# A change to a kernel

A Trainium2 kernel in Tile. Each change is traced through the code before it is run; then its result is given, and at the end why.

## The inputs

From the reference program:

~~~python
D_MODEL = 4096
BATCH = 1
SEQ = 256
DEPTH = 1
MIX_WIDTH = D_MODEL
CONV_WIDTH = MIX_WIDTH // 2
ATTN_WIDTH = MIX_WIDTH - CONV_WIDTH
HEAD_DIM = 128
N_Q_HEADS = ATTN_WIDTH // HEAD_DIM
N_KV_HEADS = max(1, N_Q_HEADS // 4)
GQA_GROUP = N_Q_HEADS // N_KV_HEADS
KV_WIDTH = N_KV_HEADS * HEAD_DIM
WINDOW = 128
BLOCK = 128
DN_ALPHA = (2.0 * DEPTH) ** 0.25
DN_BETA = (8.0 * DEPTH) ** -0.25
LN_EPS = 1e-5
NEG_INF = -1e30
OFF_CB = 0
OFF_CC = OFF_CB + CONV_WIDTH
OFF_CH = OFF_CC + CONV_WIDTH
OFF_CZ = OFF_CH + CONV_WIDTH
OFF_Q = OFF_CZ + CONV_WIDTH
OFF_K = OFF_Q + ATTN_WIDTH
OFF_V = OFF_K + KV_WIDTH
OFF_AZ = OFF_V + KV_WIDTH
PROJ_WIDTH = OFF_AZ + ATTN_WIDTH
kernel_name = "hybrid_shortconv_swa_deepnorm_encoder"
_drawn_inputs = setup_inputs
def setup_inputs(seed: int = 0) -> dict:
    key = jax.random.key(seed)
    ks = jax.random.split(key, 10)
    x = jax.random.normal(ks[0], (BATCH, SEQ, D_MODEL), jnp.float32)
    emb_ln_g = 1.0 + 0.02 * jax.random.normal(ks[1], (D_MODEL,), jnp.float32)
    emb_ln_b = 0.02 * jax.random.normal(ks[2], (D_MODEL,), jnp.float32)
    col_scale = (jnp.ones((PROJ_WIDTH,), jnp.float32)
                 .at[OFF_CH:OFF_CZ].set(DN_BETA)
                 .at[OFF_V:OFF_AZ].set(DN_BETA))
    w_in = (jax.random.normal(ks[3], (DEPTH, D_MODEL, PROJ_WIDTH), jnp.float32)
            * (D_MODEL ** -0.5) * col_scale)
    conv_w = jax.random.normal(ks[4], (DEPTH, 3, CONV_WIDTH), jnp.float32) * (3.0 ** -0.5)
    sink = 0.5 * jax.random.normal(ks[5], (DEPTH, N_Q_HEADS), jnp.float32)
    w_out = (jax.random.normal(ks[6], (DEPTH, MIX_WIDTH, D_MODEL), jnp.float32)
             * (MIX_WIDTH ** -0.5) * DN_BETA)
    ln_g = 1.0 + 0.02 * jax.random.normal(ks[7], (DEPTH, D_MODEL), jnp.float32)
    ln_b = 0.02 * jax.random.normal(ks[8], (DEPTH, D_MODEL), jnp.float32)
    return {"x": x, "emb_ln_g": emb_ln_g, "emb_ln_b": emb_ln_b, "w_in": w_in,
            "conv_w": conv_w, "sink": sink, "w_out": w_out, "ln_g": ln_g, "ln_b": ln_b}
def setup_inputs(seed=0):
    import zlib
    import numpy as np
    out = dict(_drawn_inputs(seed))
    spreads = {}
    factors = {'emb_ln_g': 2.707, 'emb_ln_b': 2.752, 'sink': 64.0, 'ln_g': 7.968, 'ln_b': 7.991}
    for name, (base, spread) in spreads.items():
        noise = np.random.default_rng([zlib.crc32(name.encode()), seed]).standard_normal(out[name].shape)
        drawn = base * np.exp(spread * noise) if base else spread * noise
        out[name] = __import__('jax').numpy.asarray(drawn.astype(out[name].dtype))
    for name, factor in factors.items():
        out[name] = (out[name] * factor).astype(out[name].dtype)
    return out
~~~

## The kernel

This version passes the check below.

~~~python
import math
from contextlib import ExitStack
import concourse.bass as bass
import concourse.tile as tile
from concourse import mybir
from concourse._compat import with_exitstack
F32 = mybir.dt.float32
F32R = mybir.dt.float32r
AF = mybir.ActivationFunctionType
ALU = mybir.AluOpType
AX = mybir.AxisListType
P = 128
D = 4096
S = 256
KT = D // P
HEADS = 16
GROUP = 4
CONV_T = 16
WINDOW = 128
LN_EPS = 1e-5
ALPHA = 2.0 ** 0.25
NEG = -1e32
HK = KT // 2
PIECE = HK * P
CHUNKS = [512] * 7 + [256] * 2
Y_ORDER = list(range(16, 32)) + list(range(16))
C_CB, C_CC, C_CH, C_CZ, C_Q, C_K, C_V, C_AZ = 0, 4, 8, 12, 16, 20, 21, 22
NG = HEADS // GROUP
W = 512
PK = PIECE // W
NPC = KT // PK
IN_ORDER = [C_K, C_V]
for _g in range(NG):
    IN_ORDER += [C_AZ + _g, C_Q + _g]
for _c in range(NG):
    IN_ORDER += [C_CC + _c, C_CH + _c, C_CZ + _c, C_CB + _c]
NS = 6
HW = W // 2
HT = S // 2
S_FIRST = IN_ORDER.index(C_CZ)
S_LAST = len(IN_ORDER) - 2
S_UNITS = "s S s S S s S s S S s".split()
def units(ci):
    if not S_FIRST <= ci <= S_LAST:
        return [("in", ci, q) for q in range(NPC)]
    q, p, us = 2 * NS // PK, 0, []
    for u in S_UNITS:
        if u == "s":
            us.append(("in", ci, q))
            q += 1
        else:
            us.append(("pair", ci, p))
            p += 1
    assert q == NPC and p == NS
    return us
IN_STEPS = [u for ci in range(len(IN_ORDER)) for u in units(ci)]
IN_PIECES = [u[1:] for u in IN_STEPS if u[0] == "in"]
IN_PAIRS = [u[1:] for u in IN_STEPS if u[0] == "pair"]
N_IN = len(IN_STEPS)
@with_exitstack
def encoder_kernel(ctx: ExitStack, tc: tile.TileContext, x, emb_g, emb_b, wi, ws, conv_w, sink, wo, ln_g, ln_b, out):
    nc = tc.nc
    PSUM = bass.MemoryType.PSUM
    const = ctx.enter_context(tc.tile_pool(name="const", bufs=1))
    wpool = ctx.enter_context(tc.tile_pool(name="wpool", bufs=3))
    small = ctx.enter_context(tc.tile_pool(name="small", bufs=4))
    ps_acc = ctx.enter_context(tc.tile_pool(name="ps_acc", bufs=4, space=PSUM))
    pps = ExitStack()
    ps_att = pps.enter_context(tc.tile_pool(name="ps_att", bufs=4, space=PSUM))
    ps_p = None
    dram = ctx.enter_context(tc.tile_pool(name="dram", bufs=1, space=bass.MemoryType.DRAM))
    yd = [dram.tile([P, GROUP, S], F32, name=f"yd{q}") for q in range(NPC - 1)]
    ctx.enter_context(tc.manual_schedule())
    steps = list(IN_STEPS)
    chunks = []
    c0 = 0
    for w in CHUNKS:
        pk = PIECE // w
        chunks.append((c0, w, pk, len(steps)))
        for q in range(KT // pk):
            steps.append(("out", c0 * KT // PIECE, q))
        c0 += w
    raw, wh, wl = {}, {}, {}
    def load(j, to=None):
        if j >= len(steps):
            return
        kind, a, b = steps[j]
        if kind == "pair":
            to = raw[j] = pc.tile([P, PIECE], F32, name="praw", bufs=3)
            nc.sync.dma_start(out=to[:, 0:4 * HW], in_=ws[IN_PAIRS.index((a, b))])
        else:
            if to is None:
                to = raw[j] = wpool.tile([P, PIECE], F32, name="wraw")
            nc.sync.dma_start(out=to, in_=wi[IN_PIECES.index((a, b))] if kind == "in" else wo[a + b])
    def sums(j):
        if j >= len(steps) or steps[j][0] != "pair":
            return
        r = raw[j].rearrange("p (b w) -> p b w", w=HW)
        nc.vector.tensor_tensor(r[:, 4:6, :], r[:, 1:3, :], r[:, 0:1, :].to_broadcast([P, 2, HW]), op=ALU.add)
        nc.vector.tensor_tensor(r[:, 6, :], r[:, 5, :], r[:, 1, :], op=ALU.add)
        nc.vector.tensor_tensor(r[:, 7, :], r[:, 6, :], r[:, 3, :], op=ALU.add)
    def part(j, t):
        return t[:, HW:] if steps[j][0] == "pair" else t
    def split_hi(j):
        over = j == len(steps) - 1
        wh[j] = wpool.tile([P, PIECE], F32R, name="whi", tag="wraw" if over else "whi")
        nc.scalar.activation(part(j, wh[j]), part(j, raw[j]), AF.Copy)
    def split_lo(j):
        over = j == len(steps) - 1
        wl[j] = wpool.tile([P, PIECE], F32R, name="wlo", tag="wraw" if over else "wlo")
        nc.vector.tensor_tensor(part(j, wl[j]), part(j, raw.pop(j)), part(j, wh[j]).bitcast(F32), op=ALU.subtract)
    def split(j):
        if j < len(steps):
            split_hi(j)
            split_lo(j)
    ident = const.tile([P, P], F32, name="ident")
    nc.gpsimd.memset(ident, 1.0)
    nc.gpsimd.affine_select(ident, ident, pattern=[[1, P]], base=0, channel_multiplier=-1,
                            compare_op=ALU.is_equal, fill=0.0)
    g_c = const.tile([P, KT], F32, name="g_c")
    b_c = const.tile([P, KT], F32, name="b_c")
    cw = const.tile([P, CONV_T, 3], F32, name="cw")
    sk = const.tile([P, HEADS], F32, name="sk")
    xT = const.tile([P, KT, 2 * S], F32R, name="xT")
    musd = const.tile([P, 2, 4], F32, name="musd")
    eps_t = const.tile([P, 1], F32, name="eps_t")
    nc.vector.memset(eps_t, LN_EPS)
    acc = {}
    def mm(j):
        _, ci, q = steps[j]
        hi, lo = wh.pop(j), wl.pop(j)
        first = j == 0 or steps[j - 1][1] != ci
        last = j == N_IN - 1 or steps[j + 1][1] != ci
        for k in range(PK):
            kt = q * PK + k
            for i in range(2):
                if first and k == 0:
                    acc[ci, i] = ps_acc.tile([P, W], F32, name="acc")
                a = acc[ci, i]
                xh, xl = xT[:, kt, i * P:(i + 1) * P], xT[:, kt, S + i * P:S + (i + 1) * P]
                hk, lk = hi[:, k * W:(k + 1) * W], lo[:, k * W:(k + 1) * W]
                nc.tensor.matmul(a, xh, hk, start=(first and k == 0), stop=False)
                nc.tensor.matmul(a, xh, lk, start=False, stop=False)
                nc.tensor.matmul(a, xl, hk, start=False, stop=(last and k == PK - 1))
    pacc, SC = {}, None
    def mm_pair(j):
        _, ci, p = steps[j]
        hi, lo = (t.pop(j).rearrange("p (b w) -> p b w", w=HW) for t in (wh, wl))
        if p == 0:
            for k in range(2):
                pacc[ci, k] = ps_p.tile([P, 2, HW], F32, name="pacc")
        a, b = 2 * p, 2 * p + 1
        x = lambda kt, i: (xT[:, kt, i * HT:(i + 1) * HT], xT[:, kt, S + i * HT:S + (i + 1) * HT])
        sc = lambda k: (SC[:, p, 0, k, :], SC[:, p, 1, k, :])
        p0, p1, c0, c1 = pacc[ci, 0], pacc[ci, 1], acc[ci, 0], acc[ci, 1]
        for (ah, al), w, o, opens, closes in (
                (x(a, 0), 2, p0[:, 0, :], True, False), (x(b, 0), 3, c0[:, 0:HW], False, False),
                (sc(3), 1, c0[:, HW:W], False, False), (x(b, 1), 7, c1[:, 0:HW], False, False),
                (sc(0), 5, p1[:, 1, :], True, False), (sc(1), 6, p0[:, 1, :], False, True),
                (sc(2), 4, p1[:, 0, :], False, True)):
            nc.tensor.matmul(o, ah, hi[:, w, :], start=(opens and p == 0), stop=False)
            nc.tensor.matmul(o, ah, lo[:, w, :], start=False, stop=False)
            nc.tensor.matmul(o, al, hi[:, w, :], start=False, stop=(closes and p == NS - 1))
    def small_chain(dst, w):
        sd = small.tile([P, w], F32, name="sd")
        nc.scalar.activation(sd, dst[:, :, 1], AF.Sqrt, bias=eps_t)
        v = small.tile([P, w], F32, name="v")
        nc.vector.tensor_scalar(v, dst[:, :, 1], LN_EPS, -0.5, op0=ALU.add, op1=ALU.mult)
        y0 = small.tile([P, w], F32, name="y0")
        nc.vector.reciprocal(y0, sd)
        t = small.tile([P, w], F32, name="t")
        nc.vector.tensor_tensor(t, y0, y0, op=ALU.mult)
        nc.vector.tensor_tensor(t, t, v, op=ALU.mult)
        nc.vector.scalar_tensor_tensor(dst[:, :, 2], t, 1.5, y0, op0=ALU.add, op1=ALU.mult)
        nc.vector.scalar_tensor_tensor(dst[:, :, 3], dst[:, :, 0], -1.0, dst[:, :, 2], op0=ALU.mult, op1=ALU.mult)
    with tc.tile_pool(name="pro", bufs=1) as pro:
        warm = small.tile([P, 1], F32, name="sd")
        nc.scalar.activation(warm, eps_t, AF.Sqrt)
        xs = [pro.tile([P, D], F32, name=f"x{i}") for i in range(2)]
        hT = pro.tile([P, KT, S], F32, name="hT")
        def x_load(i):
            for c0, c1 in ((0, 1024), (1024, 2048), (2048, 3072), (3072, 3584), (3584, 4096)):
                nc.sync.dma_start(out=xs[i][:, c0:c1], in_=x[i * P:(i + 1) * P, c0:c1])
        first = [wpool.tile([P, PIECE], F32, name=f"first{j}", tag="whi") for j in range(2)]
        x_load(0)
        nc.sync.dma_start(out=g_c, in_=emb_g)
        nc.sync.dma_start(out=b_c, in_=emb_b)
        load(0, first[0])
        load(1, first[1])
        x_load(1)
        for j in range(2, 4):
            load(j)
        nc.sync.dma_start(out=cw, in_=conv_w)
        nc.sync.dma_start(out=sk, in_=bass.AP(tensor=sink.tensor, offset=sink.offset, ap=[[0, P], [1, HEADS]]))
        load(4)
        NQ = KT // 4
        st = [pro.tile([P, NQ, 6], F32, name=f"st{i}") for i in range(2)]
        def stats(i, c):
            nc.vector.bn_stats(st[i][:, c, :], xs[i][:, c * 512:(c + 1) * 512])
        def stats_end(i):
            nc.vector.bn_aggr(musd[:, i, 0:2], st[i])
            small_chain(musd[:, i:i + 1, :], 1)
        def norm(i, q):
            sl = slice(q * 512, (q + 1) * 512)
            nc.vector.tensor_scalar(xs[i][:, sl], xs[i][:, sl], musd[:, i, 0:1], musd[:, i, 2:3],
                                    op0=ALU.subtract, op1=ALU.mult)
        def transp(i, q, pool, name):
            pt = pool.tile([P, 4, P], F32, name=name)
            for k in range(4):
                kt = q * 4 + k
                nc.tensor.transpose(pt[:, k, :], xs[i][:, kt * P:(kt + 1) * P], ident)
            return pt
        def turned1(i, q, pt):
            for k in range(4):
                kt = q * 4 + k
                nc.scalar.activation(hT[:, kt, i * P:(i + 1) * P], pt[:, k, :], AF.Identity, scale=g_c[:, kt:kt + 1],
                                     bias=b_c[:, kt:kt + 1])
        pair = {}
        def transp2(q, tiles=(0, 1)):
            for half in range(2):
                if tiles[0] == 0:
                    pair[q, half] = ps_att.tile([P, 2, S], F32, name="att")
                for k in range(2):
                    kt = q * 4 + half * 2 + k
                    for i in tiles:
                        nc.tensor.transpose(pair[q, half][:, k, i * P:(i + 1) * P], xs[i][:, kt * P:(kt + 1) * P],
                                            ident)
        def turned2(q):
            for half in range(2):
                pt = pair.pop((q, half))
                for k in range(2):
                    kt = q * 4 + half * 2 + k
                    nc.scalar.activation(hT[:, kt, :], pt[:, k, :], AF.Identity, scale=g_c[:, kt:kt + 1],
                                         bias=b_c[:, kt:kt + 1])
        for i in range(2):
            acc[0, i] = ps_acc.tile([P, W], F32, name="acc")
        def first_mm(q, i):
            for k in range(PK):
                kt = q * PK + k
                nc.tensor.matmul(acc[0, i], hT[:, kt, i * P:(i + 1) * P], first[q][:, k * W:(k + 1) * W],
                                 start=(kt == 0), stop=False)
        def x_split(q):
            sl = slice(q * 4, q * 4 + 4)
            nc.vector.tensor_copy(xT[:, sl, 0:S], hT[:, sl, :])
            nc.vector.tensor_tensor(xT[:, sl, S:2 * S], hT[:, sl, :], xT[:, sl, 0:S].bitcast(F32), op=ALU.subtract)
        for c in range(NQ):
            stats(0, c)
        stats_end(0)
        wu = ps_att.tile([P, 512], F32, name="att")
        for _ in range(2):
            nc.tensor.matmul(wu, ident, xs[0][:, 3072:3584], start=True, stop=True)
        t0 = []
        for q in range(2):
            norm(0, q)
            t0.append(transp(0, q, ps_att, "att"))
        for q in range(2):
            turned1(0, q, t0[q])
            first_mm(q, 0)
        for q in range(2, NQ):
            norm(0, q)
        for c in range(NQ):
            stats(1, c)
        transp2(2, (0,))
        transp2(3, (0,))
        stats_end(1)
        split_hi(2)
        for q in range(NQ):
            norm(1, q)
        t1 = [transp(1, q, ps_acc, "acc") for q in range(2)]
        transp2(2, (1,))
        turned1(1, 0, t1[0])
        first_mm(0, 1)
        transp2(3, (1,))
        turned1(1, 1, t1[1])
        first_mm(1, 1)
        turned2(2)
        split_lo(2)
        load(5)
        x_split(2)
        turned2(3)
        x_split(3)
        split(3)
        load(6)
        transp2(4)
        mm(2)
        turned2(4)
        x_split(4)
        split(4)
        load(7)
        transp2(5)
        mm(3)
        turned2(5)
        x_split(5)
        split(5)
        load(8)
        transp2(6)
        mm(4)
        turned2(6)
        x_split(6)
        split(6)
        load(9)
        transp2(7)
        mm(5)
        turned2(7)
        x_split(7)
        split(7)
        load(10)
        mm(6)
        split(8)
        load(11)
        x_split(0)
        split(9)
        load(12)
        x_split(1)
    n_pro = 7
    tab = const.tile([P, 2, S], F32, name="tab")
    ph = ExitStack()
    pa = ph.enter_context(tc.tile_pool(name="pa", bufs=1))
    def build_tab():
        ti = pa.tile([P, 2, S], F32, name="ti", tag="s")
        nc.gpsimd.iota(ti, pattern=[[-P, 2], [1, S]], base=0, channel_multiplier=-1,
                       allow_small_or_imprecise_dtypes=True)
        tf = pa.tile([P, 2, S], F32, name="tf", tag="p", bufs=3)
        nc.vector.tensor_scalar(tf, ti, -1.0, None, op0=ALU.mult)
        nc.vector.tensor_tensor(tf, tf, ti, op=ALU.max)
        nc.vector.tensor_scalar(ti, tf, float(WINDOW), NEG, op0=ALU.is_gt, op1=ALU.mult)
        nc.vector.tensor_tensor(tab, ti, tf, op=ALU.subtract)
    def token_tile(pool, name, ci, func, scale=1.0):
        t = pool.tile([P, 2, W], F32, name=name, tag="tm")
        for i in range(2):
            nc.scalar.activation(t[:, i, :], acc.pop((ci, i)), func, scale=scale)
        return t
    def turned(t):
        banks = []
        for b in range(2):
            ps = ps_att.tile([P, 2, S], F32, name="att")
            for c in range(2):
                for i in range(2):
                    nc.tensor.transpose(ps[:, c, i * P:(i + 1) * P], t[:, i, (2 * b + c) * P:(2 * b + c + 1) * P], ident)
            banks.append(ps)
        return banks
    def halves(hi, lo, src):
        nc.scalar.activation(hi, src, AF.Copy)
        nc.vector.tensor_tensor(lo, src, hi.bitcast(F32), op=ALU.subtract)
    st_ = {}
    kT = pa.tile([P, NG, 2, S], F32R, name="kT")
    v = pa.tile([P, 2, 2, W], F32R, name="v")
    def end_k(ci, g):
        st_["k"] = token_tile(pa, "k", ci, AF.Copy)
    def k_turn(g):
        for b, ps in enumerate(turned(st_.pop("k"))):
            halves(kT[:, 2 * b:2 * b + 2, 0, :], kT[:, 2 * b:2 * b + 2, 1, :], ps)
    def end_v(ci, g):
        for i in range(2):
            halves(v[:, i, 0, :], v[:, i, 1, :], acc.pop((ci, i)))
    def end_z(ci, g):
        st_["z"] = token_tile(pa, "z", ci, AF.Silu)
    def z_turn(g):
        zT = st_["zT"] = pa.tile([P, GROUP, S], F32, name="zT")
        for b, ps in enumerate(turned(st_.pop("z"))):
            nc.scalar.activation(zT[:, 2 * b:2 * b + 2, :], ps, AF.Copy)
    def end_q(ci, g):
        st_["q"] = token_tile(pa, "q", ci, AF.Copy, P ** -0.5)
    def q_turn(g):
        for b, ps in enumerate(turned(st_.pop("q"))):
            q = st_["q", b] = pa.tile([P, 2, 2, S], F32R, name="qhl", bufs=2)
            halves(q[:, 0, :, :], q[:, 1, :, :], ps)
    def scores(h):
        g, a = h // GROUP, h % 2
        q = st_["q", h % GROUP // 2]
        s_ps = ps_att.tile([P, 2, S], F32, name="att")
        for b in range(2):
            o = s_ps[:, b, :]
            qh, ql = q[:, 0, a, b * P:(b + 1) * P], q[:, 1, a, b * P:(b + 1) * P]
            nc.tensor.matmul(o, qh, kT[:, g, 0, :], start=True, stop=False)
            nc.tensor.matmul(o, qh, kT[:, g, 1, :], start=False, stop=False)
            nc.tensor.matmul(o, ql, kT[:, g, 0, :], start=False, stop=True)
        slope = 2.0 ** (-8.0 * (h + 1) / HEADS)
        s = pa.tile([P, 2, S], F32, name="s")
        nc.vector.scalar_tensor_tensor(s, tab, slope, s_ps, op0=ALU.mult, op1=ALU.add)
        m = small.tile([P, 2], F32, name="m")
        nc.vector.tensor_reduce(m, s, axis=AX.X, op=ALU.max)
        nm = small.tile([P, 2], F32, name="nm")
        nc.vector.tensor_scalar(nm, m, sk[:, h:h + 1], -1.0, op0=ALU.max, op1=ALU.mult)
        p = pa.tile([P, 2, S], F32, name="p", bufs=3)
        den = small.tile([P, 2], F32, name="den")
        es = small.tile([P, 2], F32, name="es")
        for b in range(2):
            nc.scalar.activation(p[:, b, :], s[:, b, :], AF.Exp, bias=nm[:, b:b + 1], accum_out=den[:, b:b + 1])
        nc.scalar.activation(es, nm, AF.Exp, bias=sk[:, h:h + 1])
        nc.vector.tensor_tensor(den, den, es, op=ALU.add)
        rd = small.tile([P, 2], F32, name="rd")
        nc.vector.reciprocal(rd, den)
        for b in range(2):
            nc.vector.tensor_scalar(p[:, b, :], p[:, b, :], rd[:, b:b + 1], None, op0=ALU.mult)
        st_["p", h] = p
    def p_tr(h):
        p = st_.pop(("p", h))
        t_ps = ps_att.tile([P, 2, S], F32, name="att")
        for kb in range(2):
            for b in range(2):
                nc.tensor.transpose(t_ps[:, kb, b * P:(b + 1) * P], p[:, b, kb * P:(kb + 1) * P], ident)
        t = st_["pT", h] = pa.tile([P, 2, 2, S], F32R, name="pT", bufs=2)
        halves(t[:, 0, :, :], t[:, 1, :, :], t_ps)
    def pv(h):
        t, g = st_.pop(("pT", h)), h // GROUP
        o_ps = ps_att.tile([P, S], F32, name="att")
        for kb in range(2):
            vh, vl = v[:, kb, 0, g * P:(g + 1) * P], v[:, kb, 1, g * P:(g + 1) * P]
            nc.tensor.matmul(o_ps, vh, t[:, 0, kb, :], start=(kb == 0), stop=False)
            nc.tensor.matmul(o_ps, vh, t[:, 1, kb, :], start=False, stop=False)
            nc.tensor.matmul(o_ps, vl, t[:, 0, kb, :], start=False, stop=(kb == 1))
        if h % GROUP == 0:
            st_["ya"] = pa.tile([P, GROUP, S], F32, name="ya")
        nc.vector.tensor_tensor(st_["ya"][:, h % GROUP, :], o_ps, st_["zT"][:, h % GROUP, :], op=ALU.mult)
        if h % GROUP == GROUP - 1:
            nc.sync.dma_start(out=yd[g], in_=st_["ya"])
    pc = None
    def open_pc():
        nonlocal pc, SC, ps_att, ps_p
        ph.close()
        pc = ph.enter_context(tc.tile_pool(name="pc", bufs=1))
        SC = pc.tile([P, NS, 2, 4, HT], F32R, name="SC")
        pps.close()
        ps_att = pps.enter_context(tc.tile_pool(name="ps_att2", bufs=2, space=PSUM))
        ps_p = pps.enter_context(tc.tile_pool(name="ps_p", bufs=2, space=PSUM))
    def x_sums(q):
        sl = slice(4 * q, 4 * q + 4)
        xf = pc.tile([P, 2, 2, S], F32, name="xf", tag="ug")
        nc.vector.tensor_tensor(xf.rearrange("p r k t -> p (r k) t"), xT[:, sl, 0:S].bitcast(F32),
                                xT[:, sl, S:2 * S].bitcast(F32), op=ALU.add)
        a11, a12, a21, a22 = (xf[:, :, k, i * HT:(i + 1) * HT] for i in range(2) for k in range(2))
        s = pc.tile([P, 2, 4, HT], F32, name="s", tag="t")
        for k, o0, o1, op in ((0, a21, a22, ALU.subtract), (1, s[:, :, 0, :], a11, ALU.subtract),
                              (2, a11, a21, ALU.subtract), (3, a12, s[:, :, 1, :], ALU.add)):
            nc.vector.tensor_tensor(s[:, :, k, :], o0, o1, op=op)
        for r in range(2):
            halves(SC[:, 2 * q + r, 0, :, :], SC[:, 2 * q + r, 1, :, :], s[:, r, :, :])
    def pair_sums(ci):
        e = st_["e", ci] = pc.tile([P, 2, 2, HW], F32, name="e")
        p0, p1 = (pacc.pop((ci, k)) for k in range(2))
        nc.scalar.activation(e[:, 0, 0, :], p0[:, 0, :], AF.Copy)
        u = e[:, 1, 0, :]
        nc.vector.tensor_tensor(u, e[:, 0, 0, :], p0[:, 1, :], op=ALU.add)
        nc.vector.tensor_tensor(e[:, 0, 1, :], p1[:, 1, :], u, op=ALU.subtract)
        nc.vector.tensor_tensor(u, u, p1[:, 0, :], op=ALU.add)
        nc.vector.tensor_tensor(e[:, 1, 1, :], p1[:, 1, :], e[:, 1, 0, :], op=ALU.subtract)
    def whole(t, ci):
        e = st_.pop(("e", ci))
        for i in range(2):
            nc.vector.tensor_tensor(t[:, i, :], acc.pop((ci, i)), e[:, i, :, :].rearrange("p b w -> p (b w)"),
                                    op=ALU.add)
    def conv_tile(name, ci, func):
        if ("e", ci) not in st_:
            return token_tile(pc, name, ci, func)
        t = pc.tile([P, 2, W], F32, name=name, tag="tm")
        whole(t, ci)
        if func is not AF.Copy:
            nc.scalar.activation(t, t, func)
        return t
    def product(name, ci, t):
        u = pc.tile([P, 2, W], F32, name=name, tag="ug")
        if ("e", ci) in st_:
            whole(u, ci)
            nc.vector.tensor_tensor(u, u, t, op=ALU.mult)
        else:
            for i in range(2):
                nc.vector.tensor_tensor(u[:, i, :], acc.pop((ci, i)), t[:, i, :], op=ALU.mult)
        return u
    def end_cc(ci, c):
        st_["c"] = conv_tile("cc", ci, AF.Copy)
    def end_ch(ci, c):
        st_["u"] = product("u", ci, st_["c"])
    def conv(c):
        t = st_["t"] = pc.tile([P, 4, S], F32, name="t")
        for b, ps in enumerate(turned(st_.pop("u"))):
            for a in range(2):
                k, d, u = 4 * c + 2 * b + a, t[:, 2 * b + a, :], ps[:, a, :]
                nc.scalar.activation(d, u, AF.Identity, scale=cw[:, k, 1:2])
                nc.vector.scalar_tensor_tensor(d[:, 1:S], u[:, 0:S - 1], cw[:, k, 0:1], d[:, 1:S],
                                               op0=ALU.mult, op1=ALU.add)
                nc.vector.scalar_tensor_tensor(d[:, 0:S - 1], u[:, 1:S], cw[:, k, 2:3], d[:, 0:S - 1],
                                               op0=ALU.mult, op1=ALU.add)
    def end_cz(ci, c):
        st_["s"] = conv_tile("sz", ci, AF.Silu)
    def end_cb(ci, c):
        st_["g"] = product("g", ci, st_["s"])
    def gate(c):
        y = st_["yc"] = st_["t"]
        for b, ps in enumerate(turned(st_.pop("g"))):
            nc.vector.tensor_tensor(y[:, 2 * b:2 * b + 2, :], ps, y[:, 2 * b:2 * b + 2, :], op=ALU.mult)
        if c < NG - 1:
            nc.sync.dma_start(out=yd[NG + c], in_=y)
    def y_load(q):
        t = st_["y", q] = pc.tile([P, GROUP, S], F32, name="yl", tag="praw", bufs=3)
        nc.sync.dma_start(out=t, in_=yd[q])
    def y_split(q):
        y = st_.pop(("y", q)) if q < NPC - 1 else st_.pop("yc")
        d = xT[:, 4 * q:4 * q + 4, :]
        halves(d[:, :, 0:S], d[:, :, S:2 * S], y)
    build_tab()
    later = {}
    def at(j, fn, *a):
        later.setdefault(j, []).append((fn, a))
    ENDS = [(C_AZ, end_z), (C_V, end_v), (C_K, end_k), (C_Q, end_q), (C_CZ, end_cz), (C_CH, end_ch), (C_CC, end_cc),
            (C_CB, end_cb)]
    def chunk_end(j, ci):
        c0, fn = next((c, f) for c, f in ENDS if IN_ORDER[ci] >= c)
        g = IN_ORDER[ci] - c0
        fn(ci, g)
        turn = {end_z: z_turn, end_k: k_turn, end_q: q_turn, end_ch: conv, end_cb: gate}.get(fn)
        if turn:
            at(j + 1 + (S_FIRST <= ci <= S_LAST), turn, g)
        if fn is end_q:
            h = g * GROUP
            for t, f, a in ((2, scores, 0), (2, scores, 1), (3, scores, 2), (4, p_tr, 0), (4, p_tr, 1), (4, scores, 3),
                            (5, pv, 0), (5, p_tr, 2), (6, pv, 1), (6, p_tr, 3), (7, pv, 2), (8, pv, 3)):
                at(j + t, f, h + a)
    c_ch0 = IN_ORDER.index(C_CH)
    nxt = n_pro + 6
    for j in range(n_pro, N_IN):
        kind, ci, q = steps[j]
        mm_pair(j) if kind == "pair" else mm(j)
        for fn, a in later.pop(j, []):
            fn(*a)
        if ci == len(IN_ORDER) - 1:
            if q < NPC - 1:
                y_load(q)
            if q:
                y_split(q - 1)
        if kind == "pair" and q == NS - 1:
            at(j + 1, pair_sums, ci)
        if ci == c_ch0 and q in (1, 3, 5):
            x_sums(q // 2)
        if steps[j + 1][1] != ci or j == N_IN - 1:
            if ci == c_ch0 - 1:
                open_pc()
            if S_FIRST <= ci <= S_LAST:
                at(j + 1, chunk_end, j + 1, ci)
            else:
                chunk_end(j, ci)
        while nxt <= j + (7 if S_FIRST <= steps[min(nxt, N_IN - 1)][1] <= S_LAST else 6):
            load(nxt)
            nxt += 1
        sums(j + 4)
        split(j + 3)
    ncs = len(chunks)
    res = {}
    p2 = R = st2 = ms2 = rows = t5 = lhs5 = None
    def bcast(src, a, n):
        return bass.AP(tensor=src.tensor, offset=src.offset + a, ap=[[0, P], [1, n]])
    emb_gr, emb_br = ctx_rows["g"], ctx_rows["b"]
    def open_p2():
        nonlocal p2, R, st2, ms2, rows, t5, lhs5, ps_att
        ph.close()
        pps.close()
        ps_att = ctx.enter_context(tc.tile_pool(name="ps_att3", bufs=4, space=PSUM))
        p2 = ctx.enter_context(tc.tile_pool(name="p2", bufs=1))
        R = p2.tile([P, 2, D], F32, name="R")
        st2 = [p2.tile([P, ncs, 6], F32, name=f"s2{i}") for i in range(2)]
        ms2 = p2.tile([P, 2, 4], F32, name="ms2")
        rows = p2.tile([P, D], F32R, name="rows")
        t5 = p2.tile([P, 2, P], F32, name="t5")
        nc.vector.memset(t5, 0.0)
        nc.vector.memset(t5[:, :, 3:5], 1.0)
        lhs5 = p2.tile([P, 2, P], F32R, name="lhs5")
    def build_rows():
        for src, slots_h, slot_l in ((ln_g, (0, 1), 2), (ln_b, (3,), 4)):
            w = p2.tile([KT, P], F32, name="lnw")
            nc.sync.dma_start(out=w, in_=src.rearrange("(a b) -> a b", b=P))
            hl = p2.tile([KT, 2, P], F32R, name="lnhl")
            nc.vector.tensor_copy(hl[:, 0, :], w)
            nc.vector.tensor_tensor(hl[:, 1, :], w, hl[:, 0, :].bitcast(F32), op=ALU.subtract)
            for r in slots_h:
                nc.sync.dma_start(out=rows[r:r + 1, :].bitcast(F32), in_=hl[:, 0, :].bitcast(F32))
            nc.sync.dma_start(out=rows[slot_l:slot_l + 1, :].bitcast(F32), in_=hl[:, 1, :].bitcast(F32))
    def res_load(n):
        if n >= ncs:
            return
        c0, w, _, _ = chunks[n]
        t = "z" if n == ncs - 1 else ""
        gb = p2.tile([P, 3, w], F32, name="gb" + t)
        xc = p2.tile([P, 2, w], F32, name="xc" + t)
        nc.sync.dma_start(out=gb[:, 0, :], in_=bcast(emb_gr, c0, w))
        nc.sync.dma_start(out=gb[:, 1, :], in_=bcast(emb_br, c0, w))
        nc.sync.dma_start(out=gb[:, 2, :], in_=bcast(ln_g, c0, w))
        for i in range(2):
            nc.sync.dma_start(out=xc[:, i, :], in_=x[i * P:(i + 1) * P, c0:c0 + w])
        res[n] = gb, xc
    def residual(n):
        gb, xc = res[n]
        for i in range(2):
            nc.vector.tensor_scalar(xc[:, i, :], xc[:, i, :], musd[:, i, 0:1], musd[:, i, 2:3],
                                    op0=ALU.subtract, op1=ALU.mult)
            nc.vector.tensor_tensor(xc[:, i, :], xc[:, i, :], gb[:, 0, :], op=ALU.mult)
            nc.vector.tensor_tensor(xc[:, i, :], xc[:, i, :], gb[:, 1, :], op=ALU.add)
    oacc = {}
    def mm_out(j, n, halves, k0=0, k1=None):
        c0, w, pk, j0 = chunks[n]
        hi, lo = wh[j], wl[j]
        for k in range(k0, k1 or pk):
            s = (j - j0) * pk + k
            for i in halves:
                if s == 0:
                    oacc[n, i] = ps_acc.tile([P, 512], F32, name="acc")[:, 0:w]
                o = oacc[n, i]
                yh, yl = xT[:, s, i * P:(i + 1) * P], xT[:, s, S + i * P:S + (i + 1) * P]
                hk, lk = hi[:, k * w:(k + 1) * w], lo[:, k * w:(k + 1) * w]
                nc.tensor.matmul(o, yh, hk, start=(s == 0), stop=False)
                nc.tensor.matmul(o, yh, lk, start=False, stop=False)
                nc.tensor.matmul(o, yl, hk, start=False, stop=(s == KT - 1))
    def end_out(n, i):
        c0, w, _, _ = chunks[n]
        r = R[:, i, c0:c0 + w]
        nc.vector.scalar_tensor_tensor(r, res[n][1][:, i, :], ALPHA, oacc.pop((n, i)), op0=ALU.mult, op1=ALU.add)
        nc.vector.bn_stats(st2[i][:, n, :], r)
        return r
    def end_out2(n, i, r):
        nc.vector.tensor_tensor(r, r, res[n][0][:, 2, :], op=ALU.mult)
    def finish_lhs(n, i):
        r = end_out(n, i)
        nc.vector.bn_aggr(ms2[:, i, 0:2], st2[i])
        small_chain(ms2[:, i:i + 1, :], 1)
        ch = small.tile([P, 1], F32R, name="ch")
        c = ms2[:, i, 3:4]
        nc.vector.tensor_copy(ch, c)
        nc.vector.tensor_tensor(t5[:, i, 1:2], c, ch.bitcast(F32), op=ALU.subtract)
        nc.vector.tensor_copy(t5[:, i, 0:3:2], ch.bitcast(F32).to_broadcast([P, 2]))
        end_out2(n, i, r)
    def finish_tr(i):
        tp = ps_att.tile([P, P], F32, name="att")
        nc.tensor.transpose(tp, t5[:, i, :], ident)
        nc.scalar.activation(lhs5[0:5, i, :], tp[0:5, :], AF.Copy)
    def finish_out(i, cs):
        for c in cs:
            sl = slice(c * 512, (c + 1) * 512)
            sh = ps_att.tile([P, 512], F32, name="att")
            nc.tensor.matmul(sh, lhs5[0:5, i, :], rows[0:5, sl], start=True, stop=True)
            nc.vector.scalar_tensor_tensor(R[:, i, sl], R[:, i, sl], ms2[:, i, 2:3], sh, op0=ALU.mult, op1=ALU.add)
            if c % 2 == 1 and c < 7 or c >= 6:
                s0 = c if c >= 6 else c - 1
                sl = slice(s0 * 512, (c + 1) * 512)
                (nc.sync if c % 4 == 1 or c == 6 else nc.scalar).dma_start(out=out[i * P:(i + 1) * P, sl], in_=R[:, i, sl])
    for n, (c0, w, pk, j0) in enumerate(chunks):
        npc = KT // pk
        for q in range(npc):
            j = j0 + q
            mm_out(j, n, (0,) if n == ncs - 1 else (0, 1))
            for fn, a in later.pop(j, []):
                fn(*a)
            if j == N_IN:
                y_split(NPC - 1)
            if j == N_IN + 1:
                open_p2()
                res_load(0)
            load(j + 6)
            if j + 3 < len(steps) - 1:
                split(j + 3)
            if j + 4 == len(steps) - 1:
                split(j + 4)
            if q == (0 if n == ncs - 1 else 5 if n == 0 else min(2, npc - 1)):
                residual(n)
            if n == 1 and q == 4:
                build_rows()
                nc.scalar.activation(small.tile([P, 1], F32, name="sd"), eps_t, AF.Sqrt)
            if n == ncs - 3 and q == 4:
                res_load(ncs - 1)
        if n < ncs - 1:
            for i in range(2):
                end_out2(n, i, end_out(n, i))
            if n + 1 < ncs - 1:
                res_load(n + 1)
    last_mm = chunks[-1][3]
    n = ncs - 1
    finish_lhs(n, 0)
    mm_out(last_mm, n, (1,))
    mm_out(last_mm + 1, n, (1,))
    finish_tr(0)
    mm_out(last_mm + 2, n, (1,), 0, 2)
    finish_out(0, range(0, 4))
    mm_out(last_mm + 2, n, (1,), 2, 8)
    mm_out(last_mm + 3, n, (1,), 0, 1)
    finish_out(0, range(4, 8))
    mm_out(last_mm + 3, n, (1,), 1, 8)
    finish_lhs(n, 1)
    finish_tr(1)
    finish_out(1, range(8))
ctx_rows = {}
_OUTS = [((S, D), 'float32')]
def kernel(**inputs):
    import numpy as _np
    import concourse.bacc as _bacc
    import concourse.tile as _tile
    from concourse import mybir as _mybir
    from concourse.bass_utils import run_bass_kernel_spmd as _run
    a = {k: _np.asarray(v) for k, v in inputs.items()}
    col = lambda v: _np.ascontiguousarray(v.reshape(KT, P).T)
    w_in = a["w_in"].reshape(KT, P, len(IN_ORDER), W)[:, :, IN_ORDER]
    wi = _np.stack([w_in[q * PK:(q + 1) * PK, :, ci].transpose(1, 0, 2).reshape(P, PIECE) for ci, q in IN_PIECES])
    ws = _np.stack([_np.stack([w_in[2 * p + k, :, ci, h * HW:(h + 1) * HW] for k, h in ((0, 1), (1, 1), (0, 0), (1, 0))],
                              axis=1).reshape(P, 4 * HW) for ci, p in IN_PAIRS])
    wo4 = a["w_out"].reshape(KT, P, D)[Y_ORDER].transpose(1, 0, 2)
    cuts = _np.cumsum([0] + CHUNKS)
    wo = _np.concatenate([wo4[:, :, c0:c1].reshape(P, -1) for c0, c1 in zip(cuts[:-1], cuts[1:])], axis=1)
    wo = _np.ascontiguousarray(wo.reshape(P, -1, PIECE).transpose(1, 0, 2))
    arrays = {
        "x": _np.ascontiguousarray(a["x"].reshape(S, D)),
        "emb_g": col(a["emb_ln_g"]),
        "emb_b": col(a["emb_ln_b"]),
        "wi": wi,
        "ws": ws,
        "conv_w": _np.ascontiguousarray(a["conv_w"].reshape(3, CONV_T, P).transpose(2, 1, 0)),
        "sink": _np.ascontiguousarray(a["sink"].reshape(HEADS)),
        "wo": wo,
        "ln_g": _np.ascontiguousarray(a["ln_g"].reshape(D)),
        "ln_b": _np.ascontiguousarray(a["ln_b"].reshape(D)),
        "emb_g_row": _np.ascontiguousarray(a["emb_ln_g"].reshape(D)),
        "emb_b_row": _np.ascontiguousarray(a["emb_ln_b"].reshape(D)),
    }
    nc = _bacc.Bacc("TRN2", target_bir_lowering=False, num_devices=1)
    ap = {}
    for k, v in arrays.items():
        ap[k] = nc.dram_tensor(f"in_{k}", v.shape, _mybir.dt.from_np(v.dtype), kind="ExternalInput").ap()
    o = nc.dram_tensor("out_0", (S, D), _mybir.dt.float32, kind="ExternalOutput").ap()
    ctx_rows["g"], ctx_rows["b"] = ap["emb_g_row"], ap["emb_b_row"]
    with _tile.TileContext(nc) as tc:
        encoder_kernel(tc, ap["x"], ap["emb_g"], ap["emb_b"], ap["wi"], ap["ws"], ap["conv_w"], ap["sink"], ap["wo"],
                       ap["ln_g"], ap["ln_b"], o)
    r = _run(nc, [{f"in_{k}": v for k, v in arrays.items()}], core_ids=[0])
    return r.results[0]["out_0"].reshape(1, S, D)
~~~

## The check

Each version is built for the chip and then run in the instruction-level simulator with its race detector on. The run must end, and the outputs must be finite and agree with the reference within bounds. A version can fail by a data race, a semaphore race, a deadlock, NaN or inf, wrong values, a read of memory that it has not written, or a refusal by the build. The simulator fills memory that was never written with NaN and refuses most reads of bytes that still belong to an earlier tile. Tile gives a tile its slot at its first write; tiles of one tag take their slots in the order in which the code first writes them, while other ready work may be reordered; a deadlock over slots is found when the kernel is built.

## Change 1, to the kernel above

~~~diff
--- before.py
+++ after.py
@@ -331,14 +331,13 @@
             nc.scalar.activation(t[:, i, :], acc.pop((ci, i)), func, scale=scale)
         return t
     def turned(t):
-        banks = []
-        for b in range(2):
-            ps = ps_att.tile([P, 2, S], F32, name="att")
-            for c in range(2):
-                for i in range(2):
-                    nc.tensor.transpose(ps[:, c, i * P:(i + 1) * P], t[:, i, (2 * b + c) * P:(2 * b + c + 1) * P], ident)
-            banks.append(ps)
-        return banks
+        return [turned_bank(t, b) for b in range(2)]
+    def turned_bank(t, b):
+        ps = ps_att.tile([P, 2, S], F32, name="att")
+        for c in range(2):
+            for i in range(2):
+                nc.tensor.transpose(ps[:, c, i * P:(i + 1) * P], t[:, i, (2 * b + c) * P:(2 * b + c + 1) * P], ident)
+        return ps
     def halves(hi, lo, src):
         nc.scalar.activation(hi, src, AF.Copy)
         nc.vector.tensor_tensor(lo, src, hi.bitcast(F32), op=ALU.subtract)
@@ -430,7 +429,7 @@
         nc.vector.tensor_tensor(xf.rearrange("p r k t -> p (r k) t"), xT[:, sl, 0:S].bitcast(F32),
                                 xT[:, sl, S:2 * S].bitcast(F32), op=ALU.add)
         a11, a12, a21, a22 = (xf[:, :, k, i * HT:(i + 1) * HT] for i in range(2) for k in range(2))
-        s = pc.tile([P, 2, 4, HT], F32, name="s", tag="t")
+        s = pc.tile([P, 2, 4, HT], F32, name="s", tag="e")
         for k, o0, o1, op in ((0, a21, a22, ALU.subtract), (1, s[:, :, 0, :], a11, ALU.subtract),
                               (2, a11, a21, ALU.subtract), (3, a12, s[:, :, 1, :], ALU.add)):
             nc.vector.tensor_tensor(s[:, :, k, :], o0, o1, op=op)
@@ -458,46 +457,57 @@
         if func is not AF.Copy:
             nc.scalar.activation(t, t, func)
         return t
-    def product(name, ci, t):
+    def factor(name, ci):
         u = pc.tile([P, 2, W], F32, name=name, tag="ug")
         if ("e", ci) in st_:
             whole(u, ci)
-            nc.vector.tensor_tensor(u, u, t, op=ALU.mult)
         else:
             for i in range(2):
-                nc.vector.tensor_tensor(u[:, i, :], acc.pop((ci, i)), t[:, i, :], op=ALU.mult)
+                nc.vector.tensor_copy(u[:, i, :], acc.pop((ci, i)))
         return u
+    def product(key, other):
+        u = st_[key]
+        nc.vector.tensor_tensor(u, u, st_[other], op=ALU.mult)
     def end_cc(ci, c):
         st_["c"] = conv_tile("cc", ci, AF.Copy)
     def end_ch(ci, c):
-        st_["u"] = product("u", ci, st_["c"])
-    def conv(c):
-        t = st_["t"] = pc.tile([P, 4, S], F32, name="t")
-        for b, ps in enumerate(turned(st_.pop("u"))):
-            for a in range(2):
-                k, d, u = 4 * c + 2 * b + a, t[:, 2 * b + a, :], ps[:, a, :]
-                nc.scalar.activation(d, u, AF.Identity, scale=cw[:, k, 1:2])
-                nc.vector.scalar_tensor_tensor(d[:, 1:S], u[:, 0:S - 1], cw[:, k, 0:1], d[:, 1:S],
-                                               op0=ALU.mult, op1=ALU.add)
-                nc.vector.scalar_tensor_tensor(d[:, 0:S - 1], u[:, 1:S], cw[:, k, 2:3], d[:, 0:S - 1],
-                                               op0=ALU.mult, op1=ALU.add)
+        st_["u"] = factor("u", ci)
+    def conv_tr(c, b):
+        if b == 0:
+            st_["t"] = [pc.tile([P, 2, S], F32, name=f"t{k}") for k in range(2)]
+        ps = st_["ps", b] = turned_bank(st_["u"], b)
+        for a in range(2):
+            k = 4 * c + 2 * b + a
+            nc.scalar.activation(st_["t"][b][:, a, :], ps[:, a, :], AF.Identity, scale=cw[:, k, 1:2])
+    def conv_mul(c, b):
+        ps = st_.pop(("ps", b))
+        for a in range(2):
+            k, d, u = 4 * c + 2 * b + a, st_["t"][b][:, a, :], ps[:, a, :]
+            nc.vector.scalar_tensor_tensor(d[:, 1:S], u[:, 0:S - 1], cw[:, k, 0:1], d[:, 1:S],
+                                           op0=ALU.mult, op1=ALU.add)
+            nc.vector.scalar_tensor_tensor(d[:, 0:S - 1], u[:, 1:S], cw[:, k, 2:3], d[:, 0:S - 1],
+                                           op0=ALU.mult, op1=ALU.add)
     def end_cz(ci, c):
         st_["s"] = conv_tile("sz", ci, AF.Silu)
     def end_cb(ci, c):
-        st_["g"] = product("g", ci, st_["s"])
-    def gate(c):
-        y = st_["yc"] = st_["t"]
-        for b, ps in enumerate(turned(st_.pop("g"))):
-            nc.vector.tensor_tensor(y[:, 2 * b:2 * b + 2, :], ps, y[:, 2 * b:2 * b + 2, :], op=ALU.mult)
+        st_["g"] = factor("g", ci)
+    def gate_tr(c, b):
+        st_["ps", b] = turned_bank(st_["g"], b)
+    def gate_mul(c, b):
+        y = st_["t"][b]
+        nc.vector.tensor_tensor(y, st_.pop(("ps", b)), y, op=ALU.mult)
         if c < NG - 1:
-            nc.sync.dma_start(out=yd[NG + c], in_=y)
+            nc.sync.dma_start(out=yd[NG + c][:, 2 * b:2 * b + 2, :], in_=y)
     def y_load(q):
         t = st_["y", q] = pc.tile([P, GROUP, S], F32, name="yl", tag="praw", bufs=3)
         nc.sync.dma_start(out=t, in_=yd[q])
     def y_split(q):
-        y = st_.pop(("y", q)) if q < NPC - 1 else st_.pop("yc")
         d = xT[:, 4 * q:4 * q + 4, :]
-        halves(d[:, :, 0:S], d[:, :, S:2 * S], y)
+        if q < NPC - 1:
+            halves(d[:, :, 0:S], d[:, :, S:2 * S], st_.pop(("y", q)))
+        else:
+            for b in range(2):
+                halves(d[:, 2 * b:2 * b + 2, 0:S], d[:, 2 * b:2 * b + 2, S:2 * S], st_["t"][b])
     build_tab()
     later = {}
     def at(j, fn, *a):
@@ -508,9 +518,20 @@
         c0, fn = next((c, f) for c, f in ENDS if IN_ORDER[ci] >= c)
         g = IN_ORDER[ci] - c0
         fn(ci, g)
-        turn = {end_z: z_turn, end_k: k_turn, end_q: q_turn, end_ch: conv, end_cb: gate}.get(fn)
+        turn = {end_z: z_turn, end_k: k_turn, end_q: q_turn}.get(fn)
         if turn:
-            at(j + 1 + (S_FIRST <= ci <= S_LAST), turn, g)
+            at(j + 1, turn, g)
+        if fn in (end_ch, end_cb):
+            key, other, tr, mul = ("u", "c", conv_tr, conv_mul) if fn is end_ch else ("g", "s", gate_tr, gate_mul)
+            if ci < len(IN_ORDER) - 1:
+                at(j + 2, product, key, other)
+                for t, f, b in ((4, tr, 0), (5, tr, 1), (5, mul, 0), (7, mul, 1)):
+                    at(j + t, f, g, b)
+            else:
+                product(key, other)
+                for f in (tr, mul):
+                    for b in range(2):
+                        at(j + 1, f, g, b)
         if fn is end_q:
             h = g * GROUP
             for t, f, a in ((2, scores, 0), (2, scores, 1), (3, scores, 2), (4, p_tr, 0), (4, p_tr, 1), (4, scores, 3),
@@ -537,6 +558,8 @@
                 open_pc()
             if S_FIRST <= ci <= S_LAST:
                 at(j + 1, chunk_end, j + 1, ci)
+            elif ci == c_ch0:
+                chunk_end(j + 1, ci)
             else:
                 chunk_end(j, ci)
         while nxt <= j + (7 if S_FIRST <= steps[min(nxt, N_IN - 1)][1] <= S_LAST else 6):
~~~

### Trace

1. Hunks in order.
- `turned` becomes a list over the new `turned_bank(t, b)`: one `att` PSUM tile and four transposes per call.
- `x_sums`: its `s` moves from tag `"t"` to tag `"e"`.
- `product(name, ci, t)` splits into `factor` (PSUM to `ug`) and an in-place `product(key, other)`.
- `conv` splits into `conv_tr` and `conv_mul`, and `gate` into `gate_tr` and `gate_mul`. Tile `t` [P,4,S] becomes `t0` and `t1` [P,2,S], and the store to `yd[NG+c]` becomes two halves.
- `y_split` takes its last piece from `st_["t"][b]`.
- `chunk_end` has new delays, and the main loop calls `chunk_end(j + 1, ci)` for `c_ch0`.

2. Geometry. `IN_ORDER` has 26 entries: K 0, V 1, AZ/Q 2 to 9, cc0 10, ch0 11, cz0 12, cb0 13, and so on to cb3 at 25. `S_FIRST` = 12, `S_LAST` = 24. Chunks outside 12..24 have 8 steps. Those inside have 11, ending in "s", with the last pair at E-1, where E is the chunk's last step. So `pair_sums` runs at E and `chunk_end(E+1, ci)` at E+1.

3. `turned`. z, k and q turns still get two banks, both transposed before use. `turned_bank` is defined in the same scope before any call and reads `ps_att` at call time, so it sees the pool that `open_pc` rebinds. Same instructions, same order.

4. Is `turn` delayed correctly for z, k, q? Those have ci at most 9, where the old added term was 0, so `at(j + 1, turn, g)` is the same.

5. Tag `e`, one buffer. `s` is 2*4*128 = 1024 floats, and `e` is 2*2*256 = 1024 floats. `x_sums` runs at q = 1, 3, 5 of ch0, and each `s` is last read by its own `halves`. The first `e` is written in `pair_sums(12)`, a chunk later. After that, e(ci) is written at E and read by `whole` at E+1; the next `e` comes at E+11. No `s` or `e` is read after its successor's first write. Space: `t` at 4096 bytes becomes 2048 + 2048, so nothing grows.

6. Do `t0` and `t1` get separate slots in a pool with bufs=1? The names differ, and with no tag given the name serves, as with `st0`/`st1` and `yd0`..`yd6`. Both are created in `conv_tr(c, 0)`; `t0` is first written there by the activation and `t1` in `conv_tr(c, 1)`.

7. Timing of ch0, last step J. `chunk_end(J+1, 11)` runs at the end of J: `factor` copies acc(11, i) at once, then product J+3, tr0 J+5, tr1 and mul0 J+6, mul1 J+8. All later than J, so none is registered on a popped index. For S chunks `chunk_end` itself runs from the list popped at E+1 and registers product at E+3, tr0 E+5, tr1 and mul0 E+6, mul1 E+8. Within E+6, `tr` 1 is listed before `mul` 0. The next chunk ends at E+11, so nothing is stranded.

8. Tag `tm`: cc is now read at the delayed product. ch0: product at J+3, and sz for cz0 is first written at J+12. Middle trip, cb0 ending at E: sz read at E+3, next cc written at E+12. Late trip: ch3 (ci 23) product at E+3, sz for ci 24 at E+12. `st_["c"]` and `st_["s"]` are not rebound between `factor` and `product`. The operand is the right one each time.

9. Tag `ug`: xf, u0, g0, u1, and so on. xf's last read (the subtractions and adds into `s`) ends at q=5 of ch0, before `factor` writes u0. u is last read by tr1 at E+6; g is written at E_cb+1 with E_cb = E+22. g is read until E_cb+6, and the next u comes at E_cb+23. No overlap.

10. `att`, two slots after `open_pc`. Before it, pending attention work ends with `pv` at J9+8, the last step of chunk 10, popped ahead of `open_pc`. Afterwards each group takes one slot at tr0 and one at tr1, both last read by the muls at E+6 and E+8. The next group's tr0 is at least a chunk later, so a third tile never precedes the release. Keys `("ps", 0/1)` are popped before the next group sets them.

11. PSUM banks and legality. In `conv_tr`, ScalarE reads bank b and writes `d`; `conv_mul` on VectorE reads the same bank. Could they collide? `d[:, 1:S]` is read from what the activation wrote, so a=0 waits on its own activation. The a=1 activation is traced earlier and reads the same PSUM tile; Tile serializes two engines on one bank within a tensor. mul0 and the tr1 activations use different banks. Each VectorE instruction has one PSUM tensor input (`u`, or the gate's `ps`), as the Trainium skill's PSUM page requires; writes go to SBUF. `factor`'s PSUM-to-SBUF `tensor_copy` is legal.

12. Boundary elements. mul: `d[:, 1:S]` with `u[:, 0:S-1]` and `cw[:, k, 0:1]`, then `d[:, 0:S-1]` with `u[:, 1:S]`; k = 4c+2b+a is 0..3 for c=0 and 12..15 for c=3. Same arithmetic as the removed loop, and b maps to old columns 2b, 2b+1.

13. `factor`, e path: `whole(u, ci)` fills both i. Other path (ci 11 and 25): copies of both i. `product` then multiplies in place in F32, the value of the removed code. The acc slots are released at the same step as before.

14. Stores. `gate_mul(c, b)` writes columns 2b:2b+2 of `yd[NG+c]` for c < 3, so two DMAs cover all four. `y_load(6)` comes in chunk 25, while cb2 (ci 21) finished its muls at E+8 in chunk 22. Tile makes the load wait for both halves, as it accesses the same DRAM tile. Next `t0`/`t1` writes wait for those stores to have read.

15. Last chunk. ci = 25: `chunk_end(N_IN-1, 25)` runs `factor`, `product` at once (sz of ci 24 was made at E+1, inside chunk 25), then registers tr0, tr1, mul0, mul1 at N_IN. The output loop pops them, then `y_split(7)` reads both `t` halves into kt 28..31. The first output step reads s = 0..3, so it does not need them. `open_p2` closes `ph` at N_IN+1, after those reads, and nothing is left registered past N_IN.

16. In-order cycles? Every wait above, slot or data, points to an instruction earlier in the traced order, on each engine, and pair `praw` loads are untouched. No cycle forms.

17. Weighing: no fault found. The riskiest new access is the delayed product's read of the single-buffer `tm` tile, closed by `at(j + 2, product, key, other)` falling nine steps before the next `tm` write. The forecast is that the version will pass.

Verdict before the run: it passes the check (chance of passing: 93 in 100).

### Result

The version passed the check.

## Why change 1 passed

A near version deadlocked:

~~~text
DeadlockException: Deadlock detected!
Tile s_3853 (needed by I-3854, InstTensorTensor from kernel.py::435) is waiting for a slot of tag 'tm' of pool 'pc' (bufs=1); all of that tag's slots are held by cc_3786.
Tile wraw_3862 (needed by I-3863, InstDMACopy from kernel.py::94) is waiting for a slot of tag 'wraw' (without tag= or offset=, a tile's tag is its name) of pool 'wpool' (bufs=3); all of that tag's slots are held by wraw_3735, wraw_3789, wraw_3821.
If the tiles on a line above must be live at the same time, raise bufs= for their tag or give some of them another tag.
  line 749, in kernel: with _tile.TileContext(nc) as tc:
~~~

From that version to this one:

~~~diff
--- before.py
+++ after.py
@@ -430,5 +430,5 @@
                                 xT[:, sl, S:2 * S].bitcast(F32), op=ALU.add)
         a11, a12, a21, a22 = (xf[:, :, k, i * HT:(i + 1) * HT] for i in range(2) for k in range(2))
-        s = pc.tile([P, 2, 4, HT], F32, name="s", tag="tm")
+        s = pc.tile([P, 2, 4, HT], F32, name="s", tag="e")
         for k, o0, o1, op in ((0, a21, a22, ALU.subtract), (1, s[:, :, 0, :], a11, ALU.subtract),
                               (2, a11, a21, ALU.subtract), (3, a12, s[:, :, 1, :], ALU.add)):
~~~

The easiest place to break is the scratch tile `s` in `x_sums`, which borrows a one-buffer tag of pool `pc`. `x_sums` runs at `q in (1, 3, 5)` of chunk `c_ch0`.

At that time the tile from `st_["c"] = conv_tile("cc", ci, AF.Copy)` already sits in tag `tm`, and its reader, `nc.vector.tensor_tensor(u, u, st_[other], op=ALU.mult)`, comes later: three steps after that chunk's last.

The near version put `s` in `tm`. Its message names exactly that: `s_3853` waits for a slot of `tm` (bufs=1), held by `cc_3786`. The slot frees only after a read that the code places behind the write of `s`. The `wraw` line is likely a consequence, since later splits on VectorE stand behind the stuck write; the message does not say so.

Here the line is `s = pc.tile([P, 2, 4, HT], F32, name="s", tag="e")`. The first other tile of `e` is written by `pair_sums` for the next chunk, and each `s` is finished by its own `halves` calls. Both shapes hold 1024 floats per partition.

The deciding rule comes from the message and the stated slot order: a tag with one buffer takes its next tile only after its holder's last read.

The trace in hindsight. The forecast was right. Step 5 decided it: it placed the three `s` tiles before the first `e` tile and matched their sizes. Step 8 found the late read of `cc` from `tm`, and step 17 called the delayed read of the `tm` tile the riskiest access; `cc` is the tile that holds the slot in the near version's message. Recounted: 26 chunks, 11 steps inside 12..24, product at J+3, next `tm` write at J+12, `e` renewed at E+11. No step's conclusion proves false here, though the counts of steps 9 and 10 do not fit the last group (ci 25): its chunk has 8 steps, so its E_cb is E+19, `g` is written at E_cb, and its turns and muls all run at E_cb+1, as step 15 has it. The run settles the doubts over slots at the build, and those over the two halves of each store and the bank sharing in the simulator only; it settles nothing about the chip (not run).

To carry over. When a scratch tile moves to another tag of a one-buffer pool, list that tag's tile live at the scratch tile's first write and find its last read. If that tag has one buffer and that read is issued later in the code on the same engine as the scratch tile's first write, an engine that `manual_schedule` orders, Tile reports a slot deadlock at build.
